# A change to a kernel

A Trainium2 kernel in raw Bass. Each change is traced through the code before it is run; then its result is given, and at the end why.

## The inputs

From the reference program:

~~~python
D_MODEL = 1024
BATCH = 1
SEQ = 256
DEPTH = 2
N_EVEN = (DEPTH + 1) // 2
N_ODD = DEPTH // 2
A_WIDTH = D_MODEL // 2
A_GROUP = 128
A_GROUPS = A_WIDTH // A_GROUP
A_CHUNK = 128
LN_EPS = 1e-5
B_WIDTH = D_MODEL // 2
B_HEAD = 64
B_HEADS = B_WIDTH // B_HEAD
LORA_W = 64
LORA_A = 64
LORA_G = 128
GN_EPS = 64e-5
SHIFT_W = 3 * B_WIDTH + LORA_W + LORA_A + LORA_G
EVEN_IN = 2 * A_WIDTH + SHIFT_W
C_HEAD = 64
C_HEADS = D_MODEL // C_HEAD
C_PATTERNS = ((128, 1), (512, 4), (2048, 16))
Q_BLOCK = 128
NEG_INF = -1e30
D_FF = 2816
CONV_WIDTH = 3
RMS_EPS = 1e-6
N_EVEN_2 = (DEPTH + 1) // 2
N_ODD_2 = DEPTH // 2
N_SUB = 3
FFN_RES = 0.5
D_FF_2 = ((8 * D_MODEL // 3 + 127) // 128) * 128
POOL_WINDOWS = (2, 4, 8, 16)
POOL_GROUPS = len(POOL_WINDOWS)
POOL_DIM = D_MODEL // 2
POOL_GROUP_DIM = POOL_DIM // POOL_GROUPS
D_SSM = D_MODEL
SSD_HEADDIM = 64
SSD_HEADS = D_SSM // SSD_HEADDIM
SSD_GROUPS = 2
D_STATE = 128
CONV_K = 4
CONV_DIM = D_SSM + 2 * SSD_GROUPS * D_STATE
def setup_inputs(seed=0):
    out = dict(first_inputs(seed))
    for name, value in second_inputs(seed + 1).items():
        if name != "x":
            out[name + "_2"] = value
    for name, value in third_inputs(seed + 2).items():
        if name != "x":
            out[name + "_3"] = value
    return out
def setup_inputs(seed=0):
    import zlib
    import numpy as np
    out = dict(_drawn_inputs(seed))
    spreads = {}
    factors = {'ev_ln_g': 5.213,
     'ev_ln_b': 4.75,
     'ev_b_s': 3.521,
     'ev_w2': 6.523,
     'ev_a0': 2.914,
     'ev_k_k': 8.0,
     'ev_k_a': 6.025,
     'ev_gn_g': 6.441,
     'ev_gn_b': 5.47,
     'od_norm': 8.0,
     'pool_scale_2': 5.388,
     'ssd_conv_b_2': 6.823,
     'ssd_d_2': 6.97,
     'ssd_norm_g_2': 3.486,
     'mla_q_norm_g_2': 8.0,
     'mla_kv_norm_g_2': 7.605,
     'gla_out_norm_3': 3.205,
     'conv_b_3': 4.033}
    for name, (base, spread) in spreads.items():
        noise = np.random.default_rng([zlib.crc32(name.encode()), seed]).standard_normal(out[name].shape)
        drawn = base * np.exp(spread * noise) if base else spread * noise
        out[name] = jnp.asarray(drawn.astype(out[name].dtype))
    for name, factor in factors.items():
        out[name] = (out[name] * factor).astype(out[name].dtype)
    return out
~~~

## The kernel

This version passes the check below. Parts that the changes do not touch are left out, as marked.

~~~python
from contextlib import ExitStack
import numpy as np
import concourse.bass as bass
from concourse import mybir
F32 = mybir.dt.float32
F32R = mybir.dt.float32r
I32 = mybir.dt.int32
ALU = mybir.AluOpType
ACT = mybir.ActivationFunctionType
P = 128
T = 256
NCH = T // P
D = 1024
KD = D // P
# ... lines 15 to 17 left out
UNIT = TILES * P
# ... lines 19 to 109 left out
def three_blocks(nc, dram, out, counts):
    S = Steps(counts)
    stack = ExitStack()
    with stack:
# ... lines 114 to 118 left out
        w_hi = sb("w_hi", [P, SLOTS, UNIT], F32R)
# ... lines 120 to 160 left out
        h_hi = sb("h_hi", [P, KD, T], F32R)
        h_lo = sb("h_lo", [P, KD, T], F32R)
        ps = [stack.enter_context(nc.psum_tensor(f"ps{i}", [P, 512], F32)) for i in range(8)]
        w_full = [sem(f"w_full{i}") for i in range(SLOTS)]
        hi_ready, unit_done = sem("hi_ready"), sem("unit_done")
# ... lines 166 to 168 left out
        ghi_done, glo_done = sem("ghi_done"), sem("glo_done")
# ... lines 170 to 210 left out
        def hi(act, n, i=0):
            if not isinstance(i, int) or n < UNITS:
# ... lines 213 to 215 left out
                act.activation(w_hi[:, n % SLOTS], ring[:, n % SLOTS], ACT.Copy).then_inc(hi_ready, 1)
        def lo(dve, n, i=0):
            if not isinstance(i, int) or n < UNITS:
                dve.wait_ge(hi_ready, n + 1 + i * 3)
                dve.tensor_tensor(w_lo[:, n % SLOTS], ring[:, n % SLOTS], w_hi[:, n % SLOTS],
                                  ALU.subtract).then_inc(lo_ready[n % SLOTS], 1)
        def lo_half(dve, n, half):
# ... lines 223 to 225 left out
            done = dve.tensor_tensor(w_lo[:, n % SLOTS, cols], ring[:, n % SLOTS, cols], w_hi[:, n % SLOTS, cols],
# ... lines 227 to 233 left out
        def a_unit(pe, n, bank, i=0, blocks=2, ks=KD, parts=None, mid=None):
            pe.wait_ge(lo_ready[n % SLOTS], n // SLOTS + 1 + i)
            s = n % SLOTS
            if parts:
                for k in range(ks):
                    pe.wait_ge(*after(f"act:{parts}.hi{k}"))
                    for b in range(2):
                        c, o = (2 * k + b) * P, ps[bank][:, b * T:(b + 1) * T]
                        pe.matmul(o, w_hi[:, s, c:c + P], h_hi[:, k], start=b == 0 and k == 0, stop=False,
                                  skip_group_check=True)
                        pe.matmul(o, w_lo[:, s, c:c + P], h_hi[:, k], start=False, stop=False, skip_group_check=True)
                for k in range(ks):
                    if k % 2 == 0:
                        pe.wait_ge(*after(f"dve:{parts}.lo{k // 2}"))
                    for b in range(2):
                        c, o = (2 * k + b) * P, ps[bank][:, b * T:(b + 1) * T]
                        done = pe.matmul(o, w_hi[:, s, c:c + P], h_lo[:, k], start=False, stop=b == 1 and k == ks - 1,
                                         skip_group_check=True)
            for b in range(0 if parts else blocks):
                if b == 1 and mid:
                    mid()
                for k in range(ks):
                    c = (2 * k + b) * P
                    done = product(pe, ps[bank][:, b * T:(b + 1) * T], (w_hi[:, s, c:c + P], w_lo[:, s, c:c + P]),
                                   h_hi[:, k], h_lo[:, k], k == 0, k == ks - 1)
            done.then_inc(unit_done, 1)
        def a_unit_by_token(pe, n, bank):
            pe.wait_ge(lo_ready[n % SLOTS], n // SLOTS + 1)
            s = n % SLOTS
            for c in range(NCH):
                o = ps[bank][:, c * T:(c + 1) * T]
                for k in range(KD):
                    t = slice(c * P, (c + 1) * P)
                    wh, wl = w_hi[:, s, k * T:(k + 1) * T], w_lo[:, s, k * T:(k + 1) * T]
                    pe.matmul(o, h_hi[:, k, t], wh, start=k == 0, stop=False)
                    pe.matmul(o, h_lo[:, k, t], wh, start=False, stop=False)
                    done = pe.matmul(o, h_hi[:, k, t], wl, start=False, stop=k == KD - 1)
# ... lines 271 to 273 left out
        def b_unit(pe, n, i, a_hi, a_lo, first, last, tag=None, far=False, banks=(2, 3, 4, 5), mid=None):
# ... lines 275 to 280 left out
            for kk, b in tiles:
# ... lines 282 to 284 left out
                done = product(pe, down_block(b, far, banks), (w_hi[:, s, c:c + P], w_lo[:, s, c:c + P]), a_hi(kk), a_lo(kk),
# ... lines 286 to 310 left out
        def norm_act_parts(act, tag, kb, shift=None, dst=0):
            for k in range(kb):
                act.wait_ge(*after(f"dve:{tag}.h{k}"))
                src, dest = hf[:, dst + k], h_hi[:, dst + k]
# ... lines 315 to 366 left out
        def norm_dve_parts(dve, tag, src, kb, gain, shift=None, dst=0, split=True, to=None):
# ... lines 368 to 373 left out
            for q in range(kb // 2 if split else 0):
                dve.wait_ge(*after(f"act:{tag}.hi{2 * q + 1}"))
                k = dst + 2 * q
                if shift is None:
                    done = dve.tensor_tensor(h_lo[:, k:k + 2], hf[:, k:k + 2], h_hi[:, k:k + 2], ALU.subtract)
                else:
                    for j in range(2):
                        done = dve.scalar_tensor_tensor(out=h_lo[:, k + j], in0=hf[:, k + j], scalar=shift(k + j),
                                                        in1=h_hi[:, k + j], op0=ALU.add, op1=ALU.subtract)
# ... lines 383 to 404 left out
        def b_stage_pe(pe, name, waits, tag, shift=0, begin=0):
            for l in range(begin, count[name]):
# ... lines 407 to 410 left out
                b_unit(pe, BASE[name] + l, 0, lambda kk: e_hi[:, 2 * l + kk - KD] if far else h_hi[:, (2 * l + kk + shift) % KD],
# ... lines 412 to 447 left out
                    before[l]()
                pe.wait_ge(z_free, zbase[name] + l - 2)
                a_unit_by_token(pe, b + l, l % 3)
        def a_stage_act(act, name, off, ch, tok=None, by_token=0, half_last=False, behind={}):
            b = BASE[name]
            def one(n, i):
                act.wait_ge(unit_done, n + 1 + i * 3)
                act.activation(mix[:, bass.ds(off + (n - b) * 512 + i * 1536, 512)], ps[(n - b) % 3][:],
                               ACT.Copy).then_inc(z_free, 1)
                hi(act, n + SLOTS, i)
            groups(act, name, 0, ch - half_last, one)
            if half_last:
                n = b + ch - 1
                act.wait_ge(unit_done, n + 1)
                act.activation(mix[:, off + (ch - 1) * 512:off + (ch - 1) * 512 + T], ps[(n - b) % 3][:, 0:T],
                               ACT.Copy).then_inc(z_free, 1)
                hi(act, n + SLOTS)
            for l in range(ch, ch + by_token):
                act.wait_ge(unit_done, b + l + 1)
                act.activation(tok(l - ch), ps[l % 3][:].rearrange("p (c n) -> p c n", c=2),
                               ACT.Copy).then_inc(z_free, 1)
                hi(act, b + l + SLOTS)
                if l in behind:
                    behind[l]()
        def a_stage_dve(dve, name, ch=None, behind={}):
            groups(dve, name, 0, ch or count[name], lambda n, i: lo(dve, n + SLOTS, i))
            for l in range(ch or count[name], count[name]):
                lo(dve, BASE[name] + l + SLOTS)
                if l in behind:
                    behind[l]()
            dve.wait_ge(z_free, zbase[name] + count[name])
        FFN_TURNS = 9
        MOD_FIRST = {"ffn0": 0, "ffn1": 9, "ffn2": 18, "ffn3": 36, "ffn4": 54}
        MOD_EACH = {"ffn0": 1, "ffn1": 1, "ffn2": 2, "ffn3": 2, "ffn4": 2}
        MOD_TURN = {name: [FFN_TURNS * q, FFN_TURNS * max(q - 2, 0)] for q, name in enumerate(MOD_FIRST)}
        m_ring = carve(14336, 2, 2, D)
        m_cs = carve(18432, D)
        m_sum = sb("m_sum", [P, 4])
        def mod_dve(dve, name, j, turn, i):
            u, each = MOD_FIRST[name] + MOD_EACH[name] * turn + j, MOD_EACH[name]
            dve.wait_ge(m_full[j], 16 * (MOD_TURN[name][j] + turn + 1) + i * 16)
            for b in range(2):
                done = dve.tensor_tensor_reduce(out=m_ring[:, j, b], in0=m_ring[:, j, b], in1=m_cs, scale=1.0, scalar=0.0,
                                                op0=ALU.mult, op1=ALU.add, accum_out=m_sum[:, 2 * j + b:2 * j + b + 1])
            done.then_inc(m_done, 1)
            if j == each - 1:
                dve.wait_ge(m_done, u + 1 + i * each)
                c, n = 2 * (u + 1 - each), 2 * each
                dve.tensor_tensor(mod[:, bass.ds(c + i * n, n)], m_sum[:, 0:n],
                                  vec[:, bass.ds(VCOL["mod_b_2"] + c + i * n, n)], ALU.add).then_inc(m_part, 1)
                dve.wait_ge(m_part, MOD_TURN[name][0] + turn + 1 + i)
        MOD_GAINS = {"ffn1": (0, (0,)), "ffn2": (0, (1, 2)), "ffn3": (1, (0,)), "ffn4": (1, (1, 2))}
        def mod_gains(dve, name):
            l, parts = MOD_GAINS[name]
            for q in parts:
                a, g = 72 * l + 24 * q, 24 * l + 8 * q
                dve.scalar_tensor_tensor(out=modg[:, g:g + 8], in0=mod[:, a + 8:a + 16], scalar=1.0,
                                         in1=V("norm_g_2", g, 8), op0=ALU.add, op1=ALU.mult)
                done = dve.tensor_scalar(modr[:, g:g + 8], mod[:, a + 16:a + 24], 1.0 if q == 1 else 0.5, None, ALU.mult)
            done.then_inc(*step(f"dve:mod.{name}"))
            dve.wait_ge(*after(f"dve:mod.{name}"))
        def ffn_order(eng, name, up, down):
            b = BASE[name]
            up(0, b, 0), up(1, b + 1, 0)
            up(2, b + 2, 0), up(3, b + 3, 0), down(0, b + 4, 0)
            turns = FFN_TURNS - 1
            with eng.Fori(0, turns, 1) as i:
                up(4, b + 5, i), up(5, b + 6, i), down(1, b + 7, i)
            for j in range(turns + 2, 11):
                up(2 * j, b + 3 * j - 1, 0), up(2 * j + 1, b + 3 * j, 0), down(j - 1, b + 3 * j + 1, 0)
            down(10, b + 32, 0)
        gb_hot, gb_rel, gb_row = below[:, 0:384], mod[:, 0:8], below[:, 384:768]
        skew = nc.dram_tensor("bias_rows", (8, P, 384), F32, kind="Internal").ap()
        def ffn_pe(pe, name, parts):
            f = int(name[3:])
            conv = name in conv_ffns
            def up(m, n, i):
                if m >= 2:
                    if conv:
                        pe.wait_ge(z_free, zbase[name] + m - 1 + i * 2)
# ... lines 528 to 535 stand in the diff
            ffn_order(pe, name, up, down)
        def ffn_act(act, name):
            f = int(name[3:])
            conv = name in conv_ffns
            def up(m, n, i):
                e = m % 2
                act.wait_ge(unit_done, n + 1 + i * 3)
                if conv:
                    c = nconv[name]
                    if 22 * c + m >= 2:
                        act.wait_ge(taps_done, 4 * (22 * c + m - 1) + i * 8)
                    act.activation(zs[:, e], ps[e][:].rearrange("p (a b) -> p a b", a=2), ACT.Copy)
                    for half in range(2):
                        done = act.activation(acc[:, e, half], ps[e][:, half * T:(half + 1) * T], ACT.Identity,
                                              scale=vat("fcw" + name[3:], 88 + 22 * half + m + i * 2),
                                              bias=vat("fcb" + name[3:], 22 * half + m + i * 2))
                    done.then_inc(z_free, 1)
                    if m < KF - 1:
                        hi(act, n + SLOTS, i)
                    act.wait_ge(taps_done, 4 * (22 * c + m + 1) + i * 8)
                    act.activation(sil[:, e], acc[:, e, 0], ACT.Silu).then_inc(silu_done, 1)
                else:
                    act.activation(sil[:, e], ps[e][:, 0:T], ACT.Silu).then_inc(silu_done, 1)
                    if m < KF - 1:
                        hi(act, n + SLOTS, i)
                act.wait_ge(g_done, 22 * f + m + 1 + i * 2)
                dst = g_hi[:, m] if isinstance(i, int) else g_hi[:, m + 2 * i]
                act.activation(dst, gf[:, e], ACT.Copy).then_inc(ghi_done, 1)
                if m == KF - 1:
                    hi(act, n + SLOTS)
                if m == 1 and name in ("ffn0", "ffn3"):
                    act.wait_ge(load_sem("c"), 16 if name == "ffn0" else 32)
                    act.activation(m_cs, m_cs, ACT.Silu).then_inc(*step(f"act:{name}.c"))
            def down(j, n, i):
                if j < 10:
                    hi(act, n + SLOTS, i)
            ffn_order(act, name, up, down)
        def ffn_dve(dve, name):
            f = int(name[3:])
            conv = name in conv_ffns
            def up(m, n, i):
                e = m % 2
                if conv:
                    c = nconv[name]
                    k = 4 * (22 * c + m)
                    dve.wait_ge(z_free, zbase[name] + m + 1 + i * 2)
                    for half in range(2):
                        dve.scalar_tensor_tensor(out=acc[:, e, half, 1:T], in0=zs[:, e, half, 0:T - 1],
                                                 scalar=vat("fcw" + name[3:], 44 + 22 * half + m + i * 2),
                                                 in1=acc[:, e, half, 1:T], op0=ALU.mult,
                                                 op1=ALU.add).then_inc(taps_done, 1)
                    for half in range(2):
                        dve.wait_ge(taps_done, k + half + 1 + i * 8)
                        dve.scalar_tensor_tensor(out=acc[:, e, half, 2:T], in0=zs[:, e, half, 0:T - 2],
                                                 scalar=vat("fcw" + name[3:], 22 * half + m + i * 2),
                                                 in1=acc[:, e, half, 2:T], op0=ALU.mult,
                                                 op1=ALU.add).then_inc(taps_done, 1)
                if m % 2 == 0:
                    lo(dve, n + SLOTS, i)
                dve.wait_ge(silu_done, 22 * f + m + 1 + i * 2)
                if 22 * f + m >= 2:
                    dve.wait_ge(glo_done, 22 * f + m - 1 + i * 2)
                if conv:
                    dve.wait_ge(taps_done, k + 4 + i * 8)
                val = acc[:, e, 1] if conv else ps[e][:, T:2 * T]
                dve.tensor_tensor(gf[:, e], val, sil[:, e], ALU.mult).then_inc(g_done, 1)
                if m % 2 == 1 and m < KF - 1:
                    lo(dve, n + SLOTS, i)
                if name in dve_alone:
                    dve.wait_ge(ghi_done, 22 * f + m + 1 + i * 2)
                    dst, src = (g_lo[:, m], g_hi[:, m]) if isinstance(i, int) else (g_lo[:, m + 2 * i], g_hi[:, m + 2 * i])
                    dve.tensor_tensor(dst, gf[:, e], src, ALU.subtract).then_inc(glo_done, 1)
                if name in MOD_FIRST and m % 2 < MOD_EACH[name]:
                    if not isinstance(i, int):
                        mod_dve(dve, name, m % 2, 1, i)
                    elif m in (2, 3):
                        if m == 2 and name in ("ffn0", "ffn3"):
                            dve.wait_ge(*after(f"act:{name}.c"))
                        mod_dve(dve, name, m % 2, 0, 0)
            def down(j, n, i):
# ... lines 616 to 913 left out
        def ev_out_part(pe, l, first, end):
# ... lines 915 to 918 left out
            for kk, b in [(i // 8, i % 8) for i in range(first, end)]:
                c = (8 * kk + b) * P
                done = product(pe, down_block(b, False), (w_hi[:, s, c:c + P], w_lo[:, s, c:c + P]), h_hi[:, 2 * l + kk],
# ... lines 922 to 1008 left out
        def ev_act(act):
# ... lines 1010 to 1023 left out
            act.activation(h_hi[:, 0:4], ev_ya, ACT.Copy).then_inc(*step("act:ev.yahi"))
# ... lines 1025 to 1046 left out
            for j in range(2):
                act.wait_ge(*after(f"dve:ev.yb{j}"))
                act.activation(h_hi[:, 4 + 2 * j:6 + 2 * j], ev_yb[:, 2 * j:2 * j + 2],
# ... lines 1050 to 1111 left out
        def ev_dve(dve):
# ... lines 1113 to 1131 left out
            dve.tensor_tensor(h_lo[:, 0:4], ev_ya, h_hi[:, 0:4], ALU.subtract).then_inc(*step("dve:ev.yalo"))
# ... lines 1133 to 1204 left out
            for j in range(2):
                dve.wait_ge(*after(f"act:ev.ybhi{j}"))
                dve.tensor_tensor(h_lo[:, 4 + 2 * j:6 + 2 * j], ev_yb[:, 2 * j:2 * j + 2], h_hi[:, 4 + 2 * j:6 + 2 * j],
# ... lines 1208 to 1471 left out
        def mla_pe(pe):
# ... lines 1473 to 1486 left out
            def values():
# ... lines 1488 to 1491 left out
                for c in range(NCH):
                    for half in range(2):
                        o = ps[4 + 2 * c + half][:]
                        for kk in range(2):
                            t = slice(c * P, (c + 1) * P)
                            e = kk * D + half * 512
                            wh, wl = w_hi[:, n % SLOTS, e:e + 512], w_lo[:, n % SLOTS, e:e + 512]
# ... lines 1499 to 1699 left out
        def ssd_pe(pe):
# ... lines 1701 to 1749 left out
            def fill(n):
                for l, kk, b in queue[:n]:
# ... lines 1752 to 1757 left out
                    done = product(pe, down_block(b, False), (w_hi[:, s, c:c + P], w_lo[:, s, c:c + P]), h_hi[:, 2 * l + kk],
# ... lines 1759 to 1829 left out
            for l in range(2, 6):
                pe.wait_ge(*after(f"dve:ssd.ylo{l - 2}"))
                far, end = l >= 4, l == 5
                b_unit(pe, BASE["ab_out"] + l, 0, lambda kk: e_hi[:, 2 * l + kk - KD] if far else h_hi[:, 2 * l + kk],
                       lambda kk: e_lo[:, 2 * l + kk - KD] if far else h_lo[:, 2 * l + kk],
                       False, end, "ssd" if end else None)
        def ssd_act(act):
# ... lines 1837 to 1882 left out
            for p in range(8):
# ... lines 1884 to 1897 left out
                if p == 1:
                    act.wait_ge(*after("pe:ssd.pool"))
                    for g in range(4):
                        done = act.activation(h_hi[:, g], bank(2 + g // 2, 2, T)[:, g % 2], ACT.Copy, scale=V("pool_scale_2", g))
# ... lines 1902 to 1910 left out
            for j in range(4):
                act.wait_ge(*after(f"dve:ssd.yn{j}"))
                act.activation(h_hi[:, 4 + 2 * j:6 + 2 * j] if j < 2 else e_hi[:, 2 * j - 4:2 * j - 2], hf[:, 2 * j:2 * j + 2],
# ... lines 1914 to 1916 left out
        def ssd_dve(dve):
# ... lines 1918 to 1965 left out
            for p in range(9):
# ... lines 1967 to 1975 left out
                if p == 2:
                    dve.wait_ge(*after("act:ssd.phi"))
                    for g in range(4):
                        done = dve.scalar_tensor_tensor(out=h_lo[:, g], in0=bank(2 + g // 2, 2, T)[:, g % 2],
                                                        scalar=V("pool_scale_2", g), in1=h_hi[:, g], op0=ALU.mult,
# ... lines 1981 to 2004 left out
            def low(j):
                dve.wait_ge(*after(f"act:ssd.yhi{j}"))
                hi_, lo_ = (h_hi[:, 4 + 2 * j:6 + 2 * j], h_lo[:, 4 + 2 * j:6 + 2 * j]) if j < 2 else \
# ... lines 2008 to 2135 left out
        def gla_act(act):
# ... lines 2137 to 2204 left out
            for q in range(4):
                act.wait_ge(*after(f"dve:gla.mx{q}"))
                p = (2 * q + 4) % KD
                act.activation(h_hi[:, p:p + 2], gl_mixed[:, 2 * q:2 * q + 2],
# ... lines 2209 to 2211 left out
        def gla_dve(dve):
# ... lines 2213 to 2274 left out
            def last_low(q):
                s, p = slice(2 * q, 2 * q + 2), (2 * q + 4) % KD
                dve.wait_ge(*after(f"act:gla.mhi{q}"))
                dve.tensor_tensor(h_lo[:, p:p + 2], gl_mixed[:, s], h_hi[:, p:p + 2], ALU.subtract).then_inc(*step(f"dve:gla.mlo{q}"))
# ... lines 2279 to 2292 left out
        with nc.Block() as block:
            @block.sync
            def _(sp):
# ... lines 2296 to 2313 left out
                def mod_unit(name, j, turn=0, i=0):
                    each = MOD_EACH[name]
                    sp.dma_start(m_ring[:, j].rearrange("p b k -> p (b k)"),
                                 dram["modw"][MOD_FIRST[name] + each * turn + j + i * each]).then_inc(m_full[j], 16)
# ... lines 2318 to 2538 left out
~~~

## The check

Each version is built for the chip and then run in the instruction-level simulator with its race detector on. The run must end, and the outputs must be finite and agree with the reference within bounds. A version can fail by a data race, a semaphore race, a deadlock, NaN or inf, wrong values, a read of memory that it has not written, or a refusal by the build. The simulator fills memory that was never written with NaN and refuses most reads of bytes that still belong to an earlier tile.

## Change 1, to the kernel above

~~~diff
--- before.py
+++ after.py
@@ -528,8 +528,11 @@
                     else:
                         pe.wait_ge(g_done, 22 * f + m - 1 + i * 2)
                 a_unit(pe, n, m % 2, i, parts=parts if m == 0 else None)
+            def turn():
+                pe.matmul(ps[7][0:32, 0:32], w_hi[:, 0, 0:32], h_hi[:, 0, 0:32], start=True, stop=True)
             def down(j, n, i):
                 pe.wait_ge(glo_done, 22 * f + 2 * j + 2 + i * 2)
+                turn()
                 b_unit(pe, n, i, lambda kk: g_hi[:, 2 * j + kk] if isinstance(i, int) else g_hi[:, 2 * j + kk + 2 * i],
                        lambda kk: g_lo[:, 2 * j + kk] if isinstance(i, int) else g_lo[:, 2 * j + kk + 2 * i],
                        j == 0, j == 10, name if j == 10 else None, far=True)
~~~

### Trace

1. Hunk one, first part: a new helper `turn()` issues one PE matmul. It writes `ps[7][0:32, 0:32]` and reads `w_hi[:, 0, 0:32]` and `h_hi[:, 0, 0:32]`, with start and stop set and no wait or increment. Second part: every `down` calls `turn()` after its `glo_done` wait and before `b_unit`.

2. Operand legality. Both inputs are F32R in SBUF on 128 partitions. The output is 32 partitions by 32 F32 columns (128 bytes) inside one PSUM bank. The stationary operand has 32 columns, so M=32 matches the output's partitions. Nothing printed makes this form illegal.

3. Slot count. `lo` waits `hi_ready, n + 1 + i * 3`, so a loop trip covers three units. `a_unit` waits `lo_ready[n % SLOTS], n // SLOTS + 1 + i`, one increment per slot per trip. Both agree only with SLOTS = 3. Slot 0 therefore belongs to units 0, 3, 6 and so on, and it is refilled continually during an FFN.

4. Who writes `w_hi[:, 0]`? ACT does, through `act.activation(w_hi[:, n % SLOTS], ring[:, n % SLOTS], ACT.Copy)`. The write covers the full UNIT, columns 0:32 included. In `ffn_act.up`, after `act.wait_ge(unit_done, n + 1 + i * 3)`, `hi(act, n + SLOTS, i)` refills the slot just consumed. The PE's release for that refill is `done.then_inc(unit_done, 1)` on the unit's last matmul, and the new matmul follows it.

5. First trip with b a multiple of 3, taking b = 0. The order is up(0,0), up(1,1), up(2,2), up(3,3), down(0,4). Unit 3 sits in slot 0. Its last matmul raises `unit_done` to 4. ACT waits for 4, then writes unit 6 into `w_hi[:, 0]`. PE meanwhile passes `glo_done >= 2` (for f=0), which m=0 and m=1 satisfy, and issues `turn()`.

6. Does the `glo_done` wait order the two? The value 2 comes from m=1's subtraction. ACT's refill stands in up(3), later in its queue than m=1's `ghi_done`. The wait says nothing about unit 6's copy, so the read can fall before, during or after the write. The reverse order is missing as well: ACT needs only unit 3's completion, and `turn()` makes no increment.

7. Middle trip, i = 4, b = 0: up(4, 5), up(5, 6), down(1, 7) stand for units 17, 18 and 19. Unit 18 is in slot 0. PE finishes 18, ACT refills slot 0 with unit 21, and `turn()` before unit 19 reads it under `glo_done >= 12`, reached by m=11. The refill belongs to m=13, so the pair is unordered again. Last down(10, 32): unit 32 follows up(21) at unit 31, slot 1. Unit 30 in slot 0 is refilled by m=20's `hi(33)` if UNITS exceeds 33, while `glo_done >= 22` comes after m=21's work. That case can close, but earlier trips do not.

8. Is another base safe? With b % 3 = 1, slot 0 holds up(2), unit b+2. ACT refills it after that unit, while up(3) on PE waits only for `g_done` at 2 (or z_free in a conv FFN) and for its own `lo_ready`. The refill remains unordered with `turn()`. With b % 3 = 2, down's own unit b+4 is in slot 0 and was copied by ACT in up(1), before `ghi_done` of m=1. Where the `glo_done` producer waits on `ghi_done`, as in the `dve_alone` branch, that orders the read, and the next refill follows down's `unit_done`. Only this residue closes; the BASE values are left out.

9. Could left-out lines 213 to 215 inside `hi` supply an order? They could hold waits before the copy. A `unit_done` count able to cover `turn()` would have to include the down unit itself, yet step 4's explicit wait names only unit n. A wait there on that later count is not shown, so nothing printed gives it.

10. Bank 7. FFN up uses banks 0 and 1, and `banks=(2, 3, 4, 5)` is the default for down. `down_block` with far=True is in unseen lines, so a collision on bank 7 stays undecided. Nobody printed reads the 32 by 32 result during the loop.

11. `h_hi[:, 0]` is the FFN's normed input. It is written before up(0), and `a_unit` still reads it in later ups, so that read looks ordered.

12. Weighing. The certain suspect is the slot 0 read: PE reads `w_hi[:, 0, 0:32]` while ACT may rewrite that slot. It arises in any FFN whose base is 0 or 1 modulo 3. The scratch product is never consumed, so output values would likely stay right. The forecast is that the race detector reports an unordered PE read against an ACT write.

Verdict before the run: it fails with a data race (chance of passing: 8 in 100).

### Result

The version failed with a data race.

~~~text
RaceCondition: Single-core race (core 0)
WRITE(w_hi) without proper synchronization with prior op READ(w_hi) which is PE instruction #1494, but this WRITE is only synchronized with PE instructions through #1493.
Prior Instruction I-2353 :  PE Matmult wait:S[glo_done]>=2 out=[dt.float32@ps7_set:[[512, 32], [1, 32]]] in=[dt.float32r@h_hi_set:[[2048, 128], [1, 32]], dt.float32r@w_hi_set:[[6144, 128], [1, 32]]] start_tensor_calc=True stop_tensor_calc=True tile_size=(128, 32) tile_position=(0, 0) 
Current Instruction I-12365 : ACT Activation wait:S[unit_done]>=19 out=[dt.float32r@w_hi_set:[[6144, 128], [1, 2048]]] in=[dt.float32@ring_set:[[6144, 128], [1, 2048]], 0, 1, 0] func=ActivationFunctionType.Copy  update:S[hi_ready]++1
~~~

## Trying a fix

Steps 5 and 6 found it. `glo_done>=2` is the first down's `turn()`, PE #1494; `unit_done>=19` fits n=18 in `up(3)`, so b=15, and #1493 is unit 18's last matmul. The scratch operand need not be a refilled slot; `h_hi` already stays fixed through the ups.

~~~diff
--- before.py
+++ after.py
@@ -530,5 +530,5 @@
                 a_unit(pe, n, m % 2, i, parts=parts if m == 0 else None)
             def turn():
-                pe.matmul(ps[7][0:32, 0:32], w_hi[:, 0, 0:32], h_hi[:, 0, 0:32], start=True, stop=True)
+                pe.matmul(ps[7][0:32, 0:32], h_hi[:, 0, 0:32], h_hi[:, 0, 0:32], start=True, stop=True)
             def down(j, n, i):
                 pe.wait_ge(glo_done, 22 * f + 2 * j + 2 + i * 2)
~~~

No `turn()` reads `w_hi` any more, so every refill of slot 0 is covered by its unit's `unit_done` again. Shapes and dtypes are unchanged. The next write of `h_hi` likely depends on the last down, which follows `turn()` on PE. The main risk is bank 7: if the left-out `down_block` puts sums there for `far=True`, the start flag clears their written bits on partitions 0:32 and the next down matmul there overwrites the running sums, a fault the first one could have hidden. Chance of passing: 60 in 100.

The patched version passed the check.

The run confirms that the simulator finds no unordered access left, bank 7 included; the patched version was not run on a chip. The patch cures the fault and adds no wait. It gives up only the weight slot as the scratch product's operand. The try's doubt about bank 7 and its "likely" about the next write of `h_hi` rested on left-out lines. Unit 18's last matmul as #1493, and the base 15, are likely readings, not printed facts.

## Why change 1 failed

The rule comes from the message: a write must be synchronized with the prior read, and a release made before that read does not cover it.

Before the change, the printed FFN reads of `w_hi` in `a_unit` stood between the unit's `lo_ready` wait and its last matmul, which raises `unit_done`.

On a chip the engines run in parallel, so the read could return mixed weights. The printed lines never consume the product, so outputs would likely be unharmed; a chip was not run.

The trace in hindsight. The forecast was right. Steps 5 and 6 decided it. The run's base is likely 15, the same residue as step 5's b = 0.

Step 7 is false in "unit 32 follows up(21) at unit 31" and "m=20's `hi(33)`". With j = 10, `b + 3 * j` gives up(21) unit 30, and unit 31 is down(9). Slot 0 is then refilled with unit 33 by m = 21, after its `ghi_done`. "That case can close" fails too: `glo_done >= 22` does not cover that refill, if it exists (not run).

Step 8's "Only this residue closes" holds for the first down alone, and so step 12's limit to bases 0 or 1 modulo 3 is too narrow. With b % 3 = 2, down(0) is unit b + 4 in slot 0, and ACT's `down` refills that slot with unit b + 7 after its up(3). The `turn()` before down(1) follows down(0)'s release and waits, for f = 0, for `glo_done >= 4`, which m = 3's subtraction reaches without waiting for that refill, so the pair is unordered (not run). The later downs repeat this; before down(10) the refill is unit b + 34, if that unit exists.

Step 9 rested on left-out lines; the message settles it for the pair it names, since the write reaches only #1493. Step 10's bank 7 doubt is settled for the simulator, because the patched version still writes there and passes.

To carry over. When an added matmul reads a rotating weight slot, check that the read is ordered after the fill that it reads, and that the next refill is ordered after the read, for example by a wait on an increment attached to that matmul or to a later matmul. A release attached to the preceding unit's last matmul does not cover it.
